# A change to a kernel

A Trainium2 kernel in Tile. Each change is traced through the code before it is run; then its result is given, and at the end why.

## The inputs

From the reference program:

~~~python
D_MODEL = 2048
BATCH = 1
SEQ = 256
DEPTH = 2
GRID_W = 64
HEAD_DIM = 128
NA_HEADS = D_MODEL // HEAD_DIM
NA_WIN_ROWS = 8
NA_WIN_COLS = 16
DIL_GROUPS = ((128, 1), (512, 4), (2048, 16))
DIL_HEADS = 8
ROPE_THETA = 500000.0
ROPE_DIM = HEAD_DIM // 4
D_FF = 4 * D_MODEL
N_MIXERS = 2
BLOCK_Q = 128
EPS = 1e-6
NEG = -1e30
kernel_name = "hybrid_natten_dilated_encoder"
_drawn_inputs = setup_inputs
def setup_inputs(seed: int = 0) -> dict:
    key = jax.random.key(seed)
    ks = jax.random.split(key, 16)
    f32 = jnp.float32
    G = len(DIL_GROUPS)
    def w(k, shape, fan_in):
        return jax.random.normal(k, shape, f32) * (fan_in ** -0.5)
    def gain(k):
        return 1.0 + 0.02 * jax.random.normal(k, (D_MODEL,), f32)
    return {
        "x": jax.random.normal(ks[0], (BATCH, SEQ, D_MODEL), f32),
        "na_norm": gain(ks[1]),
        "na_wqkv": w(ks[2], (D_MODEL, 3 * NA_HEADS * HEAD_DIM), D_MODEL),
        "na_rpb": 0.1 * jax.random.normal(ks[3], (NA_HEADS, 2 * NA_WIN_ROWS - 1, 2 * NA_WIN_COLS - 1), f32),
        "na_wo": w(ks[4], (NA_HEADS * HEAD_DIM, D_MODEL), NA_HEADS * HEAD_DIM),
        "ffn0_norm": gain(ks[5]),
        "ffn0_w1": w(ks[6], (D_MODEL, D_FF), D_MODEL),
        "ffn0_w2": w(ks[7], (D_FF, D_MODEL), D_FF),
        "dil_norm": gain(ks[8]),
        "dil_wqkv": w(ks[9], (D_MODEL, G * 3 * DIL_HEADS * HEAD_DIM), D_MODEL),
        "dil_wo": w(ks[10], (DIL_HEADS * HEAD_DIM, D_MODEL), DIL_HEADS * HEAD_DIM),
        "ffn1_norm": gain(ks[11]),
        "ffn1_w1": w(ks[12], (D_MODEL, D_FF), D_MODEL),
        "ffn1_w2": w(ks[13], (D_FF, D_MODEL), D_FF),
        "final_norm": gain(ks[14]),
    }
def setup_inputs(seed=0):
    import zlib
    import numpy as np
    out = dict(_drawn_inputs(seed))
    spreads = {}
    factors = {'na_norm': 7.214,
     'na_rpb': 2.717,
     'ffn0_norm': 2.935,
     'dil_norm': 8.0,
     'ffn1_norm': 12.824,
     'final_norm': 7.816}
    for name, (base, spread) in spreads.items():
        noise = np.random.default_rng([zlib.crc32(name.encode()), seed]).standard_normal(out[name].shape)
        drawn = base * np.exp(spread * noise) if base else spread * noise
        out[name] = __import__('jax').numpy.asarray(drawn.astype(out[name].dtype))
    for name, factor in factors.items():
        out[name] = (out[name] * factor).astype(out[name].dtype)
    return out
~~~

## The kernel

This version passes the check below. Parts that the changes do not touch are left out, as marked.

~~~python
from contextlib import ExitStack
import concourse.bass as bass
import concourse.tile as tile
from concourse import mybir
from concourse.masks import make_identity
from concourse._compat import with_exitstack
F32 = mybir.dt.float32
F32R = mybir.dt.float32r
AF = mybir.ActivationFunctionType
ALU = mybir.AluOpType
AX = mybir.AxisListType
P = 128
T = 256
# ... lines 14 to 29 left out
        self.after = [[] for _ in range(4)]
# ... lines 31 to 35 left out
def tile_encoder(ctx: ExitStack, tc: tile.TileContext, ins, out):
# ... lines 37 to 39 left out
    opool = ctx.enter_context(tc.tile_pool(name="opool", bufs=4))
    wpool = ctx.enter_context(tc.tile_pool(name="wpool", bufs=3))
    hlpool = ctx.enter_context(tc.tile_pool(name="hlpool", bufs=4))
    small = ctx.enter_context(tc.tile_pool(name="small", bufs=4))
# ... lines 44 to 66 left out
    part = Part()
    part.begin("first")
    def scratch(shape, name):
        if part.name == "first":
            return part.pool.tile(shape, F32, name=name, tag="sums", bufs=1)
        if part.name[0] == "f":
            return part.pool.tile(shape, F32, name=name, tag="h", bufs=2)
        return part.pool.tile(shape, F32, name=name, tag="p", bufs=5 + (part.name == "attention"))
    class Banks:
        pair, single = 2, 1
        spare, order = [], None
        def acc(self):
            self.pair, self.order = (self.pair + 1) % 3, None
            return banks[:, 2 * self.pair:2 * self.pair + 2, :]
# ... lines 81 to 109 left out
    def prep(i, n):
# ... lines 111 to 115 left out
        elif n in (1, 3):
# ... lines 117 to 120 left out
            part = s.w[:, 2 * u:2 * u + 2, :]
            split(hi, lo, part)
    def prep_x(s, n):
        w = s.w
        if n == 0:
            t = s.sums = part.pool.tile([P, 3, 512], F32, name="sums", tag="sums", bufs=1)
# ... lines 127 to 129 left out
        elif n == 1:
# ... lines 131 to 134 left out
            s.hs = part.pool.tile([P, 3, 512], F32R, name="hs", tag="hs", bufs=2)
            nc.scalar.copy(s.hs, s.sums)
        elif n == 2:
            ls = part.pool.tile([P, 3, 512], F32R, name="ls", tag="ls", bufs=2)
            subtract(nc.vector, ls, s.sums, s.hs.bitcast(F32))
# ... lines 140 to 153 left out
    def gemm_cols(w, col, xT, nk, done):
        acc = {}
        made = []
# ... lines 157 to 180 left out
        for j in range(2):
            def ev(j=j):
                b = part.pool.tile([P, 2, T], F32, name="b", tag="b", bufs=2)
                nc.scalar.copy(b, acc[j][:, :, T:])
                z = part.pool.tile([P, 2, T], F32, name="z", tag="z", bufs=2)
# ... lines 186 to 193 left out
    def gemm_rows(w, col, xT, ks, acc, first_k, last_k):
        made = []
        for k in ks:
            def quarter(s, a, k=k):
                if k == first_k and a == 0:
                    pair = ps.acc()
                    for tb in range(2):
                        acc[tb] = pair[:, tb, :]
# ... lines 202 to 208 left out
    def sum_banks():
        first = ps.order is None
        if first:
            l = ps.pair
            a, b = (l + 1) % 3, (l + 2) % 3
            ps.order = [2 * a, 2 * a + 1, 2 * b, 2 * b + 1, 6, 7, 2 * l, 2 * l + 1]
        order, ps.order = ps.order, ps.order[4:] + ps.order[:4]
        ps.spare = order[6:] + order[4:6] if first else order[4:]
        if now["i"] == 0:
            ps.spare = 2 * ps.spare
        ps.taken = {q: order[n] for n, q in enumerate(("2", "4", "S", "3", "1", "6", "7", "5"))}
        return ps.taken
    QUARTERS = (0, 0), (1, 0), (1, 1), (0, 1)
    STD = {(0, 0): "2", (0, 1): "3", (1, 0): "4", (1, 1): "S"}
    def gemm_pair(w, cols, A, sums_of, order, finish, split_end=False, soon=False, negated=False):
        made, q = [], {}
        first_x = [n for n, o in enumerate(order) if o[0] == "x"]
        touched = set()
        def left(pair, which):
            t, u = A[pair // 2], 2 * (pair % 2)
            if pair in sums_of and which in sums_of[pair]:
                return sums_of[pair][which]
            a, ts_ = {"A11": (0, 0), "A12": (1, 0), "S1": (0, 1), "A21": (0, 1), "A22": (1, 1)}[which]
            return [t[:, u + a, h, ts_ * P:(ts_ + 1) * P] for h in range(2)]
        def product(bank, a, b, last):
            if not q:
                q.update({k: banks[:, n, :] for k, n in sum_banks().items()})
            three(q[bank], a, b, bank not in touched, last)
# ... lines 237 to 239 left out
        for n, (kind, pair) in enumerate(order):
            k, u = pair // 2, pair % 2
            loads = [(w[k, cols[c]].rearrange("p (a n) -> p a n", n=512)[:, 2 * u:2 * u + 2, :],
                      2 - 2 * c, 4 - 2 * c) for c in (0, 1)]
            if kind == "x":
                def quarter(s, m, pair=pair, n=n):
                    for bank, a, b in X[2 * m:2 * m + 2]:
                        product(bank, left(pair, a), (s.hi[b], s.lo[b]), n == first_x[-1] and bank in "1567")
            else:
                def quarter(s, m, pair=pair, n=n):
                    tb, c = QUARTERS[m]
                    for kk in range(2):
                        b = 2 * (1 - c) + kk
                        a = (("A11", "A12"), ("A21", "A22"))[tb][kk]
                        product(STD[tb, c], left(pair, a), (s.hi[b], s.lo[b]), n == len(order) - 1 and kk == 1)
            s = Step(kind, loads, quarter)
            s.even = pair % 2 == 0
            steps.append(s)
            made.append(s)
        if split_end:
            ends = made[-2:]
            for e, s in enumerate(ends):
                def quarter(s, m, e=e):
                    tb, c = (e, m // 2) if split_end == "rows" else (m // 2, e)
                    m %= 2
                    pair = order[len(order) - 2 + m][1]
                    for kk in range(2):
                        b = 2 * (1 - c) + kk
                        a = (("A11", "A12"), ("A21", "A22"))[tb][kk]
                        product(STD[tb, c], left(pair, a), (ends[m].hi[b], ends[m].lo[b]), m == 1 and kk == 1)
                s.quarters = quarter
        if made[0] is steps[0]:
            for n in range(2):
                def arriving(s, m, pair=order[n][1]):
# ... lines 274 to 277 left out
                    xs = [(q[STD[tb, c]], left(pair, (("A11", "A12"), ("A21", "A22"))[tb][kk])) for tb in range(2)]
# ... lines 279 to 285 left out
        def begin(m):
            if m == 0:
                C = q["C"] = part.pool.tile([P, 4, 512], F32, name="C", tag="C")
# ... lines 289 to 302 left out
    def last_sum(q, tb, c, out):
        C, own = q["C"][:, 2 * tb + c, :], q[STD[tb, c]]
        if (tb, c) == (1, 0):
            subtract(nc.vector, out, own, C)
        else:
            add(nc.vector, out, C, own)
    class Norm:
        def __init__(self, n, perm, pairs=(), kept=()):
            self.n, self.perm, self.kept, self.own = n, perm, kept, None
            self.many = len(kept) > 1
            self.pairs, self.sums = pairs, {}
# ... lines 314 to 320 left out
        def transposes(self, c, half, which=(0, 1)):
            if 0 in which:
                self.tp = ps.misc()
            for a in which:
                kt = 4 * c + 2 * half + a
                for tb in range(2):
                    nc.tensor.transpose(self.tp[:, a, tb * P:(tb + 1) * P], x[:, tb, kt * P:(kt + 1) * P], ident)
        def parts(self, c, half, halves=(0, 1)):
# ... lines 329 to 331 left out
            if 2 * c + half in self.pairs:
                pair = 2 * c + half
                raw = blocks()
                for a in range(2):
                    k = 4 * c + 2 * half + a
                    src, dst = self.tp[:, a, :], raw[:, 3 + 2 * a:5 + 2 * a, :].rearrange("p u t -> p (u t)")
# ... lines 338 to 341 left out
                if self.many or pair in self.kept:
                    own_parts(raw, xT, half)
                    if pair in self.kept:
                        i = pair if self.n == 0 else now["i"] + (1 if self.many and pair != self.kept[-1] else 3)
                        steps[i].after[0].append(lambda: differences(raw))
                        steps[i].after[2].append(lambda: self.keep(pair, raw))
                    return
                t = part.pool.tile([P, 2, 3, P], F32R, name="xs", tag="xs", bufs=3)
                self.sums[pair] = sums_and_parts(raw, xT, half, t)
                return
            for which, a in [(which, 2 * half + a) for which in ("hi", "lo") for a in halves]:
# ... lines 353 to 370 left out
        def keep(self, pair, raw):
            if self.own is None:
                self.own = part.pool.tile([P, 2, 4, P], F32R, name="xk", tag="xk")
            if self.many:
                three = part.pool.tile([P, 2, 3, P], F32R, name="xs", tag="xs", bufs=len(self.kept))
                own = self.own[:, :, pair % 4, :]
            else:
                three, own = self.own[:, :, :3, :], self.own[:, :, 3, :]
            sum_parts(raw, three, own)
            self.sums[pair] = named(three, own)
# ... lines 381 to 412 left out
    def blocks():
        return part.pool.tile([P, 7, P], F32, name="h", tag="h", bufs=4 if part.name == "first" else 2)
    def ends(t, half):
        return [t[:, 2 * half:2 * half + 2, h, :].rearrange("p a (u t) -> p a u t", u=2) for h in range(2)]
    def whole(b):
        return b[:, 3:7, :].rearrange("p (a u) t -> p a u t", u=2)
    def own_parts(b, t, half):
        hi, lo = ends(t, half)
        nc.scalar.copy(hi, whole(b))
        subtract(nc.vector, lo, whole(b), hi.bitcast(F32))
    def differences(b):
        subtract(nc.vector, b[:, 0:5:4, :], b[:, 3:5, :], b[:, 4:7:2, :])
        subtract(nc.vector, b[:, 1, :], b[:, 3, :], b[:, 4, :])
        subtract(nc.vector, b[:, 2, :], b[:, 5, :], b[:, 1, :])
    def sum_parts(b, sums, kept):
        both = (sums, b[:, 0:3, :]), (kept, b[:, 4, :])
        for to, src in both:
            nc.scalar.copy(to[:, 0], src)
        for to, src in both:
            subtract(nc.vector, to[:, 1], src, to[:, 0].bitcast(F32))
    def named(sums, kept=None):
        names = {name: [sums[:, h, n, :] for h in range(2)] for n, name in enumerate(("S3", "S2", "S4"))}
        if kept is not None:
            names["S1"] = [kept[:, h, :] for h in range(2)]
        return names
    def sums_and_parts(b, t, half, sums):
        differences(b)
        hi, lo = ends(t, half)
        nc.scalar.copy(hi, whole(b))
        nc.scalar.copy(sums[:, 0], b[:, 0:3, :])
        subtract(nc.vector, lo, whole(b), hi.bitcast(F32))
        subtract(nc.vector, sums[:, 1], b[:, 0:3, :], sums[:, 0].bitcast(F32))
        return named(sums)
# ... lines 446 to 475 left out
    def at(i, pe=None, post=None, quarter=1):
# ... lines 477 to 480 left out
    def pending_norm(get, bc):
        def chunk_done(step, c, delay=0, late=0):
            i = steps.index(step)
            for half in range(2):
                at(i + 1 + delay, lambda half=half: get().transposes(c, half), lambda half=half: get().parts(c, half),
                   quarter=1 + half + late)
# ... lines 487 to 501 left out
    class NaHeads:
        def __init__(self, c):
            self.c = c
        def load_bias(self, h):
            if h == 0:
                self.bias = part.pool.tile([P, 4, 6, GRID_W], F32, name="bias", tag="bias", bufs=2)
# ... lines 508 to 515 left out
        def qk(self, which):
            t = [part.pool.tile([P, 4, T], F32R, name="qk", tag="mid", bufs=9) for _ in range(2)]
# ... lines 518 to 533 left out
        def s1_post(self, h):
            p = part.pool.tile([P, 2, T], F32, name="p", tag="p", bufs=6)
# ... lines 536 to 550 left out
        def s2_post(self, h):
            t = [part.pool.tile([P, 2, T], F32R, name="pT", tag="p", bufs=6) for _ in range(2)]
# ... lines 553 to 559 left out
                three(o[:, 0, :], [vo[self.c][:, h, i, kt * P:(kt + 1) * P] for i in range(2)],
                      [t[:, kt, :] for t in pT], kt == 0, kt == 1)
        def s3_post(self, h):
            t = vo[self.c]
            split(t[:, h, 0, :], t[:, h, 1, :], self.o[:, 0, :])
    def softmax_top(p):
        m = small.tile([P, 2], F32, name="m", tag="m")
        nc.vector.tensor_reduce(out=m, in_=p, op=ALU.max, axis=AX.X, negate=True)
        return m
    def softmax_rest(p, m):
        z = small.tile([P, 2], F32, name="sum", tag="sum")
        for tb in range(2):
            nc.scalar.activation(p[:, tb, :], p[:, tb, :], AF.Exp, bias=m[:, tb:tb + 1],
                                 accum_out=z[:, tb:tb + 1])
        nc.vector.reciprocal(z, z)
        for tb in range(2):
            nc.vector.tensor_scalar(out=p[:, tb, :], in0=p[:, tb, :], scalar1=z[:, tb:tb + 1], scalar2=None,
                                    op0=ALU.mult)
    wqkv = ins["na_wqkv"]
    NA_TASKS = ("s1", 0), ("s1", 1), ("s1", 2), ("s2", 0), ("s1", 3), ("s2", 1), ("s3", 0), ("s2", 2), \
        ("s3", 1), ("s2", 3), ("s3", 2), ("s3", 3)
    def head_values(made, q, cp):
        def high(tb, n, src):
            if vo[2 * cp + n] is None:
                vo[2 * cp + n] = opool.tile([P, 4, 2, T], F32R, name="vo", tag="o")
            nc.scalar.activation(vo[2 * cp + n][:, :, 0, tb * P:(tb + 1) * P], src.rearrange("p (h d) -> p h d", d=P),
                                 AF.Copy, scale=n0.r[:, tb:tb + 1])
        def low(tb, n, src):
            hi, lo = [vo[2 * cp + n][:, :, i, tb * P:(tb + 1) * P] for i in range(2)]
            nc.vector.scalar_tensor_tensor(out=lo, in0=src.rearrange("p (h d) -> p h d", d=P),
                                           scalar=n0.r[:, tb:tb + 1], in1=hi.bitcast(F32),
                                           op0=ALU.mult, op1=ALU.subtract)
        i = steps.index(made[-1]) + cp
        for m, (tb, n) in enumerate(QUARTERS):
            if cp:
                made[-1].after[m].append(lambda tb=tb, n=n: last_sum(q, tb, n, q["C"][:, 2 * tb + n, :]))
            def source(tb=tb, n=n):
                return q["C"][:, 2 * tb + n, :] if cp else q[STD[tb, n]]
            at_after(i, m, lambda tb=tb, n=n, source=source: high(tb, n, source()))
            at_after(i + (m + 1) // 4, (m + 1) % 4, lambda tb=tb, n=n, source=source: low(tb, n, source()))
    for cp, pairs, order in ((0, (), range(8)), (1, V_PAIRS, (0, 1, 4, 5, 2, 6, 7, 3))):
        gemm_pair(wqkv, (8 + 2 * cp, 9 + 2 * cp), n0.xT, n0.sums, [("x" if k in pairs else "s", k) for k in order],
                  lambda made, q, cp=cp: head_values(made, q, cp))
    parts = {len(steps) + 1: "attention"}
    for c in range(4):
        H = NaHeads(c)
        H.done = {}
        i = len(steps)
        for n, which in enumerate("qk"):
            made = gemm_cols(wqkv, n * D + c * 512, n0.xT, 4, lambda zs, H=H, which=which: H.done[which](zs))
            made[-1].evac.insert(0, lambda H=H, which=which: H.done.__setitem__(which, H.qk(which)))
        for h in range(4):
            at(i + 1 + h, None, lambda H=H, h=h: H.load_bias(h))
        at(i + 6, None, H.mask_bias)
        for n, (task, h) in enumerate(NA_TASKS):
            u = n * 16 // 12
            j, n = i + 9 + u // 2, 1 + 2 * (u % 2)
            at(j, lambda H=H, h=h, task=task: getattr(H, task + "_pe")(h), lambda: None, quarter=n)
            at_after(j, n, lambda H=H, h=h, task=task: getattr(H, task + "_post")(h))
            if task == "s1":
                if n == 1:
                    at(j, lambda: None, lambda H=H, h=h: H.s1_rest(h), quarter=1)
                else:
                    at(j, None, lambda H=H, h=h: H.s1_rest(h))
    def out_rows(w, xT, nk, norm, chunk_done, order, late_block=None):
        accs = [{} for _ in range(NB)]
        for c, k in order:
            made = gemm_rows(w, c * 512, xT, [k], accs[c], 0, nk - 1)
            if k == nk - 1:
                add_rows(made, c, accs[c], norm, chunk_done, late_block)
    def begin_norm(n, perm, pairs=(), kept=()):
        norms[n] = Norm(n, perm, pairs + kept, kept)
        return pending_norm(lambda: norms[n], n == 2)
    FF_PAIRS, FF_KEPT = (2, 4, 6), (5,)
    def ff_order(pairs, order=range(8)):
        return [("x" if k in pairs else "s", k) for k in order]
    parts[len(steps) + 9] = "feed-forward"
    out_rows(ins["na_wo"], vo, 4, lambda: norms[1], begin_norm(1, False, FF_PAIRS, FF_KEPT),
             [(c, k) for c in range(3) for k in range(3)] + [(c, 3) for c in range(3)] + [(3, k) for k in range(4)], 2)
    def ffn(norm, w1, w2, next_norm, next_done):
# ... lines 640 to 648 stand in the diff
                    nc.scalar.activation(c, c, AF.Relu, scale=norm.r[:, tb:tb + 1])
                    nc.scalar.activation(c, c, AF.Square)
                for m, (tb, n) in enumerate(QUARTERS):
                    made[-1].after[m].append(lambda tb=tb, n=n: last_sum(q, tb, n, q["C"][:, 2 * tb + n, :]))
                    if m < 2:
                        at_after(i, m, lambda tb=tb, n=n: squared_relu(tb, n))
                    else:
                        at_after(i, 1, lambda tb=tb, n=n: steps[i + 2].ahead.append(lambda: squared_relu(tb, n)))
                        at_after(i, m, lambda m=m: steps[i + 2].kind != "x" and steps[i + 2].ahead[m - 2]())
                for r in range(4):
                    held = {}
                    def pe(r=r, held=held):
                        held["t"] = t = ps.misc()
                        for a in range(2):
                            f = 2 * r + a
                            for tb in range(2):
                                nc.tensor.transpose(t[:, a, tb * P:(tb + 1) * P],
                                                    q["C"][:, 2 * tb + f // 4, f % 4 * P:(f % 4 + 1) * P], ident)
                    def post(r=r, held=held):
                        c, half, pair = 2 * cp + r // 2, r % 2, 4 * cp + r
                        if half == 0:
                            hT[c] = opool.tile([P, 4, 2, T], F32R, name="hT", tag="o")
                        if pair in pairs2:
                            raw = blocks()
# ... lines 673 to 678 stand in the diff
                            raw = blocks()
                            nc.scalar.copy(raw[:, 3:7, :].rearrange("p (a u) t -> p a (u t)", u=2), held["t"])
                            own_parts(raw, hT[c], half)
                            def late_sums():
                                t = part.pool.tile([P, 2, 3, P], F32R, name="hs", tag="h", bufs=2)
                                sum_parts(raw, t, hT[c][:, 2 * half, :, P:])
                                sums[pair] = named(t)
                            steps[i + 6].after[0].append(lambda: differences(raw))
                            steps[i + 6].after[2].append(late_sums)
                        else:
                            to = hT[c][:, 2 * half:2 * half + 2]
                            split(to[:, :, 0, :], to[:, :, 1, :], held["t"])
                    at(i + 1, pe, post, quarter=r)
            for cp in range(2):
                more = g and not cp
                order = ff_order(FF_PAIRS + FF_KEPT, (0, 1, 2, 5, 3, 4, 6, 7)) if more else ff_order(FF_PAIRS)
                gemm_pair(w1, (4 * g + 2 * cp, 4 * g + 2 * cp + 1), norm.xT, norm.sums, order, lambda made, q, cp=cp: hidden(made, q, cp))
            w2g = w2[4 * g:4 * (g + 1)]
            def to(cp, tb, c):
                return x[:, tb, cp * 1024 + c * 512:cp * 1024 + (c + 1) * 512]
            def residual(made, q, cp, parted, last=last, final=final):
                def put(tb, c):
                    add(nc.vector, to(cp, tb, c), to(cp, tb, c), q[STD[tb, c]])
                def early(n):
                    C = q["C"]
                    if n == 0:
                        o = x[:, 0, cp * 1024:(cp + 1) * 1024]
                        add(nc.vector, o, o, C[:, 0:2, :].rearrange("p a n -> p (a n)"))
                    else:
                        subtract(nc.vector, to(cp, 1, 0), to(cp, 1, 0), C[:, 2, :])
                        add(nc.vector, to(cp, 1, 1), to(cp, 1, 1), C[:, 3, :])
                def bring(first=0):
                    nc.gpsimd.dma_start(x[:, first:, cp * 1024:(cp + 1) * 1024],
                                        q["C"][:, 2 * first:, :].rearrange("p (t a) n -> p t (a n)", a=2),
                                        accum_op=ALU.add)
                if not parted:
                    i = steps.index(made[-1])
                    if last and not final:
                        for n in range(2):
                            made[-1].after[n].append(lambda n=n: early(n))
                    else:
                        at_after(i + 1, 1, bring)
                    for m, (tb, c) in enumerate(QUARTERS):
                        made[-1].after[m].append(lambda tb=tb, c=c: put(tb, c))
                    if final:
                        for c in range(2):
                            at(i + 4 + c, None, lambda c=c: next_norm().squares(c))
                    elif last:
                        for c in (2 * cp, 2 * cp + 1):
                            made[-1].post.append(lambda c=c: next_norm().squares(c))
                            next_done(made[-1], c, c % 2)
                    return
                if final:
                    f = fin[0]
                    made[5].evac.append(lambda: bring(1))
                    made[-2].after[0].append(lambda: early(0))
                    made[-2].after[1] += [lambda: put(0, 0), lambda: f.square(2, 0), lambda: f.times_gain(2, 0),
                                          lambda: f.three_parts(0)]
                    made[-2].after[3] += [lambda: put(0, 1), lambda: f.square(3, 0), lambda: f.times_gain(0, 1),
                                          lambda: f.root(0)]
                    made[-1].after[1] += [lambda: put(1, 0), lambda: f.by_scalar(1, 0), lambda: f.square(2, 1),
                                          lambda: f.with_gain(0, 0), lambda: f.with_gain(3, 0),
                                          lambda: f.three_parts(1), lambda: f.by_scalar(2, 0)]
                    made[-1].after[3] += [lambda: put(1, 1), lambda: f.square(3, 1), lambda: f.times_gain(2, 1),
                                          lambda: f.root(1), lambda: f.by_vector(0, 1), lambda: f.by_scalar(1, 1),
                                          lambda: f.with_gain(3, 1), lambda: f.by_scalar(2, 1)]
                    return
                for tb in range(2):
                    made[-2].after[1 + 2 * tb].append(lambda tb=tb: put(tb, 0))
                for n in range(2):
                    made[-2].after[1 + n].append(lambda n=n: early(n))
                made[-2].post.append(lambda: next_norm().squares(NB - 2))
                for tb in range(2):
                    made[-1].after[1 + 2 * tb].append(lambda tb=tb: put(tb, 1))
                made[-1].post.append(lambda: next_norm().squares(NB - 1))
                made[-2].post.append(lambda: ps.spare.extend([ps.taken["2"], ps.taken["4"]]))
                next_done(made[-2], NB - 2, late=1)
                next_done(made[-1], NB - 1, late=1)
            for cp in range(2):
                parted = last and cp == 1
                order = range(8) if cp or last and not final else (0, 1, 2, 4, 3, 6, 5, 7)
                pairs = pairs2 + (second,) * (cp and not last)
# ... lines 761 to 767 stand in the diff
    n2 = norms[2]
    wd = ins["dil_wqkv"]
    first_v = {}
    dil_oT = [None] * 2
    rope = {}
    def load_rope():
        for name in ("rope_c", "rope_s"):
            rope[name] = part.pool.tile([32, T], F32, name=name)
            nc.scalar.dma_start(rope[name], ins[name])
    def make_rope():
        dm = part.pool.tile([P, 2, 512], F32, name="dmask", tag="mid", bufs=9)
        nc.scalar.dma_start(dm, ins["dmask"].rearrange("p (t k) -> p t k", t=2))
        rope["mask"] = dm
        for which, scale in (("q", SCALE), ("k", 1.0)):
            a = part.pool.tile([P, T], F32, name="ra", tag="ra" + which)
            b = part.pool.tile([32, T], F32, name="rb", tag="rb" + which)
            nc.vector.tensor_scalar(out=a, in0=n2.bc, scalar1=scale, scalar2=None, op0=ALU.mult)
            nc.vector.tensor_tensor(out=b, in0=a[:32], in1=rope["rope_s"], op=ALU.mult)
            nc.vector.tensor_tensor(out=a[:32], in0=a[:32], in1=rope["rope_c"], op=ALU.mult)
            rope[which] = (a, b)
    SWAP = [(i + 16) % 32 for i in range(32)]
    class DilHeads:
        def __init__(self, hh):
            self.hh = hh
            self.q, self.k, self.v, self.sc = {}, {}, first_v[hh], {}
        def qk(self, which, g):
            dt = F32R if g == 0 else F32
            t = [part.pool.tile([P, 4, T], dt, name="qk", tag="mid", bufs=9) for _ in range(2 if g == 0 else 1)]
            getattr(self, which)[g] = t
            a, b = rope[which]
            def turn(j, z):
                o = z if g == 0 else t[0][:, 2 * j:2 * j + 2, :]
                sh = part.pool.tile([32, 2, T], F32, name="sh", tag="p", bufs=5)
                nc.vector.stream_shuffle(sh, z[:32], SWAP)
                nc.vector.tensor_tensor(out=sh, in0=sh, in1=b.unsqueeze(1).to_broadcast([32, 2, T]), op=ALU.mult)
                nc.vector.tensor_tensor(out=o, in0=z, in1=a.unsqueeze(1).to_broadcast([P, 2, T]), op=ALU.mult)
                nc.vector.tensor_tensor(out=o[:32], in0=o[:32], in1=sh, op=ALU.add)
            def parts(j, z):
                if g == 0:
                    split(t[0][:, 2 * j:2 * j + 2, :], t[1][:, 2 * j:2 * j + 2, :], z)
            def done(zs):
                late.append(lambda: turn(0, zs[0]))
                late.append(lambda: [turn(1, zs[1]), parts(0, zs[0])])
                late.append(lambda: parts(1, zs[1]))
            return done
        def v_out(self, g, acc):
            t = part.pool.tile([P, 2, 512], F32, name="v", tag="mid", bufs=9)
            self.v[g] = t
            for tb in range(2):
                nc.scalar.activation(t[:, tb, :], acc[tb], AF.Copy, scale=n2.r[:, tb:tb + 1])
        def s1_pe(self, h, g):
            s = ps.misc()
            self.s = s
            n = T if g == 0 else P
            for tb in range(2):
                blk = slice(tb * P, (tb + 1) * P)
                keys = slice(0, T) if g == 0 else blk
                q, k = [t[:, h, blk] for t in self.q[g]], [t[:, h, keys] for t in self.k[g]]
                if g == 0:
                    three(s[:, tb, :], q, k, True, True)
                else:
                    nc.tensor.matmul(s[:, tb, :n], q[0], k[0], start=True, stop=True)
        def s1_scores(self, h, g):
            if h % 2 == 0 and g == 0:
                pool, tag = ((opool, "o"), (part.pool, "sc"))[h // 2]
                self.sc[h // 2] = pool.tile([P, 2, 2, 512], F32, name="sc", tag=tag)
            p = self.sc[h // 2][:, h % 2]
            ks = (slice(0, 256), slice(256, 384), slice(384, 512))[g]
            n = T if g == 0 else P
            nc.vector.tensor_tensor(out=p[:, :, ks], in0=self.s[:, :, :n], in1=rope["mask"][:, :, ks], op=ALU.add)
            if g == 2:
                self.top = softmax_top(p)
        def s1_post(self, h, g):
            if g == 2:
                softmax_rest(self.sc[h // 2][:, h % 2], self.top)
            else:
                self.s1_scores(h, g)
        def s2_pe(self, h):
            p = self.sc[h // 2][:, h % 2]
            self.pt = [ps.misc() for _ in range(2)]
# ... lines 848 to 853 left out
        def s2_post(self, h):
            pT = part.pool.tile([P, 4, T], F32R, name="dpT", tag="mid", bufs=9)
            hi, lo = pT[:, 0:2, :], pT[:, 2:4, :]
            t = part.pool.tile([P, 2, T], F32, name="dpTd", tag="p", bufs=5)
# ... lines 858 to 909 left out
    gemm_pair(wd, (4, 5), n2.xT, n2.sums, ff_order((5, 6), (0, 1, 2, 3, 5, 4, 6, 7)), two_groups)
    gemm_pair(wd, (10, 16), n2.xT, n2.sums, ff_order((5, 6, 7), (0, 1, 2, 5, 3, 6, 7, 4)), one_half)
    s0 = len(steps)
    parts[s0 + 1] = "second attention"
# ... lines 914 to 945 left out
    class Final:
        perm = False
        def __init__(self):
            self.ss = small.tile([P, 2, NB], F32, name="ss", tag="ss", bufs=2)
            self.part = small.tile([P, 2], F32, name="part", tag="part", bufs=1)
# ... lines 951 to 969 left out
        def three_parts(self, tb):
            o = self.part[:, tb:tb + 1]
            nc.vector.tensor_reduce(out=o, in_=self.ss[:, tb, :NB - 1], op=ALU.add, axis=AX.X)
            nc.vector.tensor_scalar(out=o, in0=o, scalar1=1.0 / D, scalar2=EPS, op0=ALU.mult, op1=ALU.add)
        def root(self, tb):
            ms = small.tile([P, 1], F32, name="fms", tag="fms", bufs=2)
            nc.vector.tensor_scalar(out=ms, in0=self.ss[:, tb, NB - 1:], scalar1=1.0 / D,
                                    scalar2=self.part[:, tb:tb + 1], op0=ALU.mult, op1=ALU.add)
# ... lines 978 to 1074 left out
    for i, s in enumerate(steps):
        now["i"] = i
        if i in parts:
            part.begin(parts[i])
# ... lines 1079 to 1100 left out
        if i:
            p = steps[i - 1]
            p.w = p.hi = p.lo = p.hs = p.sums = None
    part.end()
# ... lines 1105 to 1157 left out
~~~

## The check

Each version is built for the chip and then run in the instruction-level simulator with its race detector on. The run must end, and the outputs must be finite and agree with the reference within bounds. A version can fail by a data race, a semaphore race, a deadlock, NaN or inf, wrong values, a read of memory that it has not written, or a refusal by the build. The simulator fills memory that was never written with NaN and refuses most reads of bytes that still belong to an earlier tile. Tile gives a tile its slot at its first write; tiles of one tag take their slots in the order in which the code first writes them, while other ready work may be reordered; a deadlock over slots is found when the kernel is built. The race detector takes semaphore waits and drains, with what follows from them, as order. Queue order serves between TensorE's matmuls and transposes, except in the row-tile case below; on another engine it does not order a compute instruction's write after an earlier compute instruction's read, whatever the distance. It also counts as data races, when nothing orders them, two engines on one PSUM bank and 32-partition quadrant, reads included; two matmuls from different row tiles of one tiling mode into one bank and quadrant; and two Pool instructions in which different Q7 cores both read or both write the same 16 partitions, the cores being counted from each operand's start partition. A wait on an engine's compute instruction covers its earlier compute instructions. Most reads of SBUF or PSUM bytes last written under another tensor's name are refused, padding included.

## Change 1, to the kernel above

~~~diff
--- before.py
+++ after.py
@@ -640,9 +640,10 @@
         for g in range(4):
             last = g == 3
             final = last and next_done is None
-            pairs2, second = ((3, 5) if last and not final else (2, 3, 5)), None if last else 6
+            pairs2, second = (2, 3, 5), None if last else 6
+            once = 3 if last and not final else None
             hT, sums = [None] * 4, {}
-            def hidden(made, q, cp, hT=hT, sums=sums, pairs2=pairs2, second=second):
+            def hidden(made, q, cp, hT=hT, sums=sums, pairs2=pairs2, second=second, once=once):
                 i = steps.index(made[-1]) + 1
                 def squared_relu(tb, n):
                     c = q["C"][:, 2 * tb + n, :]
@@ -673,6 +674,13 @@
                             nc.scalar.copy(raw[:, 3:7, :].rearrange("p (a u) t -> p a (u t)", u=2), held["t"])
                             def parts_of(c=c, half=half, raw=raw, pair=pair):
                                 t = part.pool.tile([P, 2, 3, P], F32R, name="hs", tag="hsum", bufs=3)
+                                if pair == once:
+                                    own_parts(raw, hT[c], half)
+                                    differences(raw)
+                                    own = part.pool.tile([P, 2, P], F32R, name="h1", tag="h", bufs=2)
+                                    sum_parts(raw, t, own)
+                                    sums[pair] = named(t, own)
+                                    return
                                 sums[pair] = sums_and_parts(raw, hT[c], half, t)
                             steps[i + (3 if cp else 2 * r - 1)].after[1].append(parts_of)
                         elif pair == second:
@@ -761,7 +769,7 @@
                 if final and cp:
                     order = (0, 1, 2, 3, 5, 4, 6, 7)
                 elif parted:
-                    order, pairs = (0, 1, 2, 4, 3, 5, 6, 7), (3, 5)
+                    order, pairs = (0, 1, 3, 4, 2, 5, 6, 7), (2, 5)
                 gemm_pair(w2g, (2 * cp, 2 * cp + 1), hT, sums, ff_order(pairs, order), lambda made, q, cp=cp, parted=parted: residual(made, q, cp, parted),
                           ("rows" if final else "columns") if parted else False, parted and not final, not last or final)
     ffn(norms[1], ins["ffn0_w1"], ins["ffn0_w2"], lambda: norms[2], begin_norm(2, True, (4,), (5, 6, 7)))
~~~

### Trace

1. The hunks in order.
 - `pairs2 ... = (2, 3, 5), None if last else 6`: the last group of the first feed-forward gains pair 2 as a seven-product ("x") pair. It touches tag `hsum`, tag `h` through `blocks()`, and `hT[1]`.
 - `once = 3 if last and not final else None`, passed as a default argument of `hidden`.
 - `parts_of`: for pair 3 it writes `hT` first, then differences, then a new tile `h1` [128, 2, 128] F32R under tag `h`, bufs 2.
 - The parted order becomes (0, 1, 3, 4, 2, 5, 6, 7) with x pairs (2, 5). It touches the sequence of products in the eight PSUM banks.

2. Which pairs are x in group 3. For cp 0, `pairs = pairs2 + (second,) * (cp and not last)` adds nothing, so x is 2, 3, 5 in order `range(8)`. For cp 1 (`parted`) x is 2 and 5, at positions 4 and 5. Pair 3 is therefore x once and standard once; 2 and 5 are x twice. In the other `ffn` call, where `final` holds, `once` is None and `pairs2` is (2, 3, 5) as before.

3. Does pair 3 leave the right operands for both uses? The blocks are b3 = A11, b4 = A21, b5 = A12, b6 = A22. `subtract(nc.vector, b[:, 0:5:4, :], b[:, 3:5, :], b[:, 4:7:2, :])` gives b0 = A11−A21 and overwrites b4 with A21−A22, which is S1 in this code's sign. In `sums_and_parts` the differences come first, so the A21 place of `hT` holds S1. The map in `left` agrees: "S1" and "A21" both give (0, 1). A standard use after that would read S1 as A21.
 The new branch calls `own_parts(raw, hT[c], half)` before `differences(raw)`, so `hT` keeps the true A21. For x, `named(t, own)` supplies S1 from `h1`, and `which in sums_of[pair]` finds it first. For the standard use "A21" is not among the names, so `left` falls through to `hT`. Both uses get the right values.

4. Pairs 2 and 5 still go through `sums_and_parts`, so their A21 is lost. Is either used as standard in group 3? In cp 0 both are x; in cp 1 `pairs` is (2, 5). Neither is. `split_end` rewrites the last two steps as standard: order[6] and order[7] are pairs 6 and 7, both plain. Closed.

5. Shapes and engines of the new branch. `sum_parts(raw, t, own)` does `nc.scalar.copy(to[:, 0], src)`: t[:, 0] is [128, 3, 128] against b[:, 0:3, :], and own[:, 0] is [128, 128] against b[:, 4, :]. The vector subtracts write index 1 of each, with `to[:, 0].bitcast(F32)`. `named` reads `kept[:, h, :]` for h 0 and 1, both written. All are SBUF operands of ScalarE and VectorE on 128 partitions starting at 0, so no start-quadrant difference arises. For b4, the copy and the subtract of `own_parts` read it before `differences` overwrites it; they are accesses of one Tile-tracked tile, so Tile orders that write after both.

6. Slots of tag `h` (2). In group 3, with i the first step of the second w1 pass, the transposes sit at i+1, quarters 0 to 3. Raw 2 is first written at quarter 2 and raw 3 at quarter 3, filling both slots. `steps[i + (3 if cp else 2 * r - 1)]` puts pair 2 at i+3, whose last read frees raw 2. Pair 3 runs at i+5: raw 3 is live and `h1` takes the free slot. `sum_parts` then ends raw 3.
 The next tile is raw 5 at step 1 of w2 cp 0, which takes raw 3's slot; `h1` stays live. Raw 5 ends at step 3 of that pass (`3 if cp`). `second` is None, so no raw 6 and no late `hs` come in group 3.
 `h1` is last read by pair 3 as x, at step 3 of w2 cp 0.

7. Could another `h` tile be wanted while `h1` and raw 5 are both live? `scratch` gives tag `h` in this part. Most bodies that call it are left out. If `squares` is such a caller, its calls in group 3 cp 0 are on `made[-1].post`, after step 7, when both tiles are free. The wait for `h1`'s slot would be on matmuls of step 3, whose left-hand sums are produced in the w1 pass. No cycle appears in the printed lines. Earlier groups hold a similar pair: `late_sums` takes an `h` slot beside raw 6 and keeps it through a w2 pass.

8. Slots of `hsum` (3). Group 2 uses pairs 2, 3, 5, last read in its w2 cp 1, before any group 3 `hsum` write at i+3 of a later pass. Group 3 now writes three instead of two: pairs 2 and 3 in w1, pair 5 at step 3 of w2 cp 0. Three tiles in three slots, with no fourth. Pair 5 is read at step 5, after it is written. Pair 3's `t` lives only through cp 0.

9. `hT[1]` is created when r is 2, and its first write moves from the immediate `split` to i+3. The first writes stay in the order hT[0] at i+1, hT[1] at i+3, hT[2] in the next pass. `hT[1]` is first read by w2 at pair 2, after both halves have been written at i+3 and i+5. Its opool slot belonged to group 2's `hT`, whose readers precede. No inversion.

10. The x at step 2 of w2 cp 0 in place of the first x at step 3. Banks "1", "5", "6", "7" are now touched one step sooner. Those are `order[4:]` in `sum_banks`, the `spare` banks that `misc` can hand to transposes. The transposes are at step 1, `at(i + 1, pe, post, quarter=r)`, and each bank is evacuated by its `post`. A product into such a bank follows through Tile's bank-level ordering, which covers the collision the Trainium skill's PSUM page warns of. `three(..., bank not in touched, last)` passes the start flag from the lazily kept `touched`, so the first x, now pair 2, opens those banks. `first_x[-1]` is still index 5, so they close where they did.

11. `steps[i + 2].kind != "x" and steps[i + 2].ahead[m - 2]()` changes sides. For the second `hidden` of group 3, step i+2 is w2 cp 0 position 2, formerly "s", now "x", so the call is skipped and the consumption of `ahead` rests with left-out lines. Is the square then dropped, or run too late for the transposes of C at i+1? Groups 0 to 2 have position 2 of (0, 1, 2, 4, 3, 6, 5, 7) as pair 2, an x, with the same callback in that pass, and their results are correct in the checked version. The x path consuming `ahead` must therefore run those squares in time. That code keys on the step kind as far as printed lines show.

12. Parted order. Positions 4 and 5 stay the x steps, so `begin`, `made[-2].post` and the spare extension keep their places. Weight loads use `k, u = pair // 2, pair % 2` per pair, so the reorder brings matching weights. `s.even` is now true at positions 0, 3, 4, 6; no printed line reads it. `negated` is unchanged.

13. Space: `h1` is 1,024 bytes per partition in an `h` slot already sized by the 3,584-byte `blocks()` tile; `hsum` keeps 3 buffers. No growth.

14. Weighing. No certain fault was found. The riskiest access is the standard read of pair 3's A21 in the parted pass; it is closed by `own_parts(raw, hT[c], half)` standing before `differences(raw)`. Next is the `h1` slot, closed by raw 2 ending at i+3. What remains is the left-out handling of `ahead` and of `scratch`. The forecast is a pass.

Verdict before the run: it passes the check (chance of passing: 85 in 100).

### Result

The version passed the check. It also gave the right result on a Trainium2 chip.

## Why change 1 passed

A near version deadlocked:

~~~text
DeadlockException: Deadlock detected!
Tile h1_8106 (needed by I-8108, InstTensorCopy from kernel.py::430) is waiting for a slot of tag 'h' of pool 'feed-forward' (bufs=2); all of that tag's slots are held by h_8027, h_8039.
Tile w_8131 (needed by I-8132, InstDMACopy from kernel.py::99) is waiting for a slot of tag 'w' (without tag= or offset=, a tile's tag is its name) of pool 'wpool' (bufs=3); all of that tag's slots are held by w_7984, w_8045, w_8085.
If the tiles on a line above must be live at the same time, raise bufs= for their tag or give some of them another tag.
  line 1162, in kernel: with tile.TileContext(nc) as tc:
~~~

From that version to this one:

~~~diff
--- before.py
+++ after.py
@@ -642,5 +642,5 @@
             final = last and next_done is None
             pairs2, second = (2, 3, 5), None if last else 6
-            once = 2 if last and not final else None
+            once = 3 if last and not final else None
             hT, sums = [None] * 4, {}
             def hidden(made, q, cp, hT=hT, sums=sums, pairs2=pairs2, second=second, once=once):
@@ -770,5 +770,5 @@
                     order = (0, 1, 2, 3, 5, 4, 6, 7)
                 elif parted:
-                    order, pairs = (0, 1, 2, 4, 3, 5, 6, 7), (3, 5)
+                    order, pairs = (0, 1, 3, 4, 2, 5, 6, 7), (2, 5)
                 gemm_pair(w2g, (2 * cp, 2 * cp + 1), hT, sums, ff_order(pairs, order), lambda made, q, cp=cp, parted=parted: residual(made, q, cp, parted),
                           ("rows" if final else "columns") if parted else False, parted and not final, not last or final)
~~~

The tightest place is tag `h` with `bufs=2`. In group 3, raw 2 and raw 3 come from `blocks()` at `i + 1` and fill both slots. `h1` is a third `h` tile. `steps[i + (3 if cp else 2 * r - 1)]` finishes pair 2 at `i + 3` and pair 3 at `i + 5`. With `once = 3`, pair 2 takes `sums_and_parts`, which makes no `h` tile, and raw 2 ends. `h1` then has a slot while raw 3 is live.

With `once = 2`, `h1` is due at `i + 3`. The message has `h1_8106`, needed by I-8108, waiting while `h_8027` and `h_8039` hold tag `h`: likely raw 2 and raw 3, which it does not name. Raw 2 cannot end, since the `kept` copy in `sum_parts` that waits also reads its `b[:, 4, :]`; raw 3 is finished only at `i + 5`. The `w` wait is likely a consequence. The message states the deciding rule: a tile waits while all its tag's slots are held.

The values hold because `own_parts` precedes `differences`, so `hT` keeps A21 for pair 3's standard use, while `named(t, own)` serves the x use. The order with `(2, 5)` keeps pair 3 standard in the parted pass.

The trace in hindsight. Step 6 decided it: raw 2 ends at `i + 3`, before `h1` is first written at `i + 5`; steps 3 and 4 closed the values. Recounted: 1,024 bytes for `h1`, 3,584 for `blocks()`, x at positions 2, 3, 5 and then 4, 5. Step 7 (callers of `scratch`), step 11 (who consumes `ahead`) and step 12 (`s.even`) rested on left-out lines or on inference. The pass settles these doubts for the simulator, and the right result on the chip agrees. Step 6 did not note that choosing pair 2 instead would have needed a third slot.

To carry over. When a change adds a tile to a tag whose slots are already filled by staged blocks, list which of them have had their last read before the new tile's first write. Check also whether the instruction that first writes it reads one of the holders.
